# A change to a kernel

A Trainium2 kernel in Tile for eight cores. Each change is traced through the code before it is run; then its result is given, and at the end why.

## The inputs

From the reference program:

~~~python
D_MODEL = 1024
BATCH = 1
SEQ = 256
DEPTH = 1
CHUNK = 64
SB_BLOCK = 128
SB_HEADS = 8
SB_HEAD_DIM = 64
SB_WIDTH = SB_HEADS * SB_HEAD_DIM
RET_HEADS = 8
RET_QK_DIM = 64
RET_V_DIM = 128
RET_QK_WIDTH = RET_HEADS * RET_QK_DIM
RET_V_WIDTH = RET_HEADS * RET_V_DIM
IN_COLS = 3 * SB_WIDTH + 2 * RET_QK_WIDTH + 2 * RET_V_WIDTH
N_BRANCHES = 2
ROPE_BASE = 10000.0
N_GROUPS = 4
EXPERTS_PER_GROUP = 4
N_EXPERTS = N_GROUPS * EXPERTS_PER_GROUP
TOP_K_IN_GROUP = 2
D_FF_EXPERT = 512
EPS = 1e-6
kernel_name = "hybrid_stickbreak_retention_hmoe"
_drawn_inputs = setup_float32
def setup_float32(seed: int = 0) -> dict:
    key = jax.random.key(0)
    ks = jax.random.split(key, 20)
    f32 = jnp.float32
    def w(k, shape, fan_in):
        return jax.random.normal(k, shape, f32) * (fan_in ** -0.5)
    def gain(k, shape):
        return 1.0 + 0.02 * jax.random.normal(k, shape, f32)
    L = DEPTH
    return {
        "x": jax.random.normal(ks[0], (BATCH, SEQ, D_MODEL), f32),
        "norm_mix_g": gain(ks[1], (L, D_MODEL)),
        "w_in": w(ks[2], (L, D_MODEL, IN_COLS), D_MODEL),
        "w_gate": w(ks[3], (L, D_MODEL, N_BRANCHES * D_MODEL), D_MODEL),
        "b_gate": 0.02 * jax.random.normal(ks[4], (L, N_BRANCHES * D_MODEL), f32),
        "w_sb_out": w(ks[5], (L, SB_WIDTH, D_MODEL), SB_WIDTH),
        "w_ret_out": w(ks[6], (L, RET_V_WIDTH, D_MODEL), RET_V_WIDTH),
        "ret_norm_g": gain(ks[7], (L, RET_V_WIDTH)),
        "w_out": w(ks[8], (L, D_MODEL, D_MODEL), D_MODEL),
        "norm_ffn_g": gain(ks[9], (L, D_MODEL)),
        "w_group_router": w(ks[10], (L, D_MODEL, N_GROUPS), D_MODEL),
        "b_group_router": 0.01 * jax.random.normal(ks[11], (L, N_GROUPS), f32),
        "w_expert_router": w(ks[12], (L, D_MODEL, N_EXPERTS), D_MODEL),
        "b_expert_router": 0.01 * jax.random.normal(ks[13], (L, N_EXPERTS), f32),
        "w_exp_gate": w(ks[14], (L, N_EXPERTS, D_MODEL, D_FF_EXPERT), D_MODEL),
        "w_exp_up": w(ks[15], (L, N_EXPERTS, D_MODEL, D_FF_EXPERT), D_MODEL),
        "w_exp_down": w(ks[16], (L, N_EXPERTS, D_FF_EXPERT, D_MODEL), D_FF_EXPERT),
        "norm_final_g": gain(ks[17], (D_MODEL,)),
    }
def setup_float32(seed=0):
    import zlib
    import numpy as np
    out = dict(_drawn_inputs(seed))
    spreads = {}
    factors = {'b_gate': 4.699,
     'ret_norm_g': 22.508,
     'b_group_router': 32.787,
     'b_expert_router': 28.134,
     'norm_final_g': 8.255,
     'norm_ffn_g': 7.38}
    for name, (base, spread) in spreads.items():
        noise = np.random.default_rng([zlib.crc32(name.encode()), seed]).standard_normal(out[name].shape)
        drawn = base * np.exp(spread * noise) if base else spread * noise
        out[name] = __import__('jax').numpy.asarray(drawn.astype(out[name].dtype))
    for name, factor in factors.items():
        out[name] = (out[name] * factor).astype(out[name].dtype)
    return out
def setup_inputs():
    return {k: jnp.asarray(v).astype(jnp.bfloat16) for k, v in setup_float32(0).items()}
~~~

## The kernel

This version passes the check below. Parts that the changes do not touch are left out, as marked.

~~~python
import ml_dtypes
import numpy as np
import concourse.bass as bass
from concourse import mybir
F32 = mybir.dt.float32
F32R = mybir.dt.float32r
BF16 = mybir.dt.bfloat16
ALU = mybir.AluOpType
ACTF = mybir.ActivationFunctionType
AX = mybir.AxisListType
GROUPS = [list(range(8))]
EPS = 1e-6
# ... lines 13 to 29 left out
def _tables():
# ... lines 31 to 38 left out
    s = np.arange(256)[:, None]
    t = np.arange(256)[None, :]
    dist = np.where(s // 64 <= t // 64, np.abs(t - s), 1e9)
    swap = np.zeros((128, 128))
    for d in range(128):
        swap[d, (d + 64) % 128] = 1.0
    i = np.arange(128)
    b = {
        "nmask": np.where(i[:, None] < i[None, :], 0.0, -1e30),
        "ntri": np.where(i[:, None] >= i[None, :], -1.0, 0.0),
        "swap": swap,
        "dist": np.concatenate([dist[:128, :], dist[128:, 128:]], 1),
    }
    btab, bo = _pack(b, ml_dtypes.bfloat16)
    ident = np.ascontiguousarray(np.eye(128).astype(ml_dtypes.bfloat16))
    lg = np.log(1.0 - 2.0 ** (-5.0 - np.arange(8, dtype=np.float64))).astype(np.float32)
    lgt = np.ascontiguousarray(np.repeat(lg[:, None], 128, 1))
    i = np.arange(128)
    m = {
# ... lines 58 to 63 stand in the diff
    for c in range(8):
        hb[c, :, c % 2] = 1.0
    return ftab, fo, btab, bo, ident, lgt, mtab, mo, np.ascontiguousarray(hb)
def kernel(tc, ins, outs):
    nc = tc.nc
    PSUM = bass.MemoryType.PSUM
    ftab, fo, btab, bo, idt, lgt, mtab, mo, hbt = _tables()
    fdram = nc.inline_tensor(ftab, "ftab")
    bdram = nc.inline_tensor(btab, "btab")
    idram = nc.inline_tensor(idt, "idt")
# ... lines 74 to 93 stand in the diff
        def ld(dst, n, src, off):
            nc.sync.dma_start(w[:, :, dst:dst + n], src[:, :, bass.ds(spid * n + off, n)])
        ld(0, 64, win, 1536)
        ld(64, 64, win, 2048)
        ft = sb.tile([128, ftab.shape[1]], F32, name="ft")
        ld(128, 64, win, 0)
        ld(192, 64, win, 512)
# ... lines 101 to 109 stand in the diff
        nc.sync.dma_start(wrt[:], ins["w_ret_out"][0].rearrange("(h d) c -> d h c", d=128))
        wsb = sb.tile([128, 8, 128], BF16, name="wsb")
        for q in range(2):
            nc.sync.dma_start(wsb[q * 64:q * 64 + 64], ins["w_sb_out"][0].rearrange("(h d) c -> d h c", d=64))
        wof = sb.tile([128, 8, 1024], BF16, name="wof")
        wosrc = ins["w_out"][0].rearrange("(r p) c -> p r c", p=128)
# ... lines 116 to 118 left out
        def ld_out(q):
            nc.sync.dma_start(wof[:, 2 * q:2 * q + 2], wosrc[:, 2 * q:2 * q + 2])
        def ld_exp(u):
            q, k = divmod(u, 3)
            es = slice(q * 2, q * 2 + 2)
            if k == 0:
                nc.sync.dma_start(wg[:, es], ins["w_exp_gate"][0, es].rearrange("e (p j) f -> p e j f", j=8))
            elif k == 1:
                nc.sync.dma_start(wu[:, es], ins["w_exp_up"][0, es].rearrange("e (p j) f -> p e j f", j=8))
# ... lines 128 to 159 stand in the diff
        nc.vector.tensor_copy(gmixf[:], gmix[:])
        xT = sb.tile([128, 8, 256], F32R, name="xT")
        xv = x[:].rearrange("p t (k j) -> p t j k", j=8)
        xp = [bank(q, [128, 2, 256], BF16, name=f"xp{q}") for q in range(4)]
# ... lines 164 to 175 stand in the diff
        wsrc = w[:, :, 0:128].rearrange("p j (s h d) -> p j s h d", s=2, h=2)
# ... lines 177 to 195 stand in the diff
        qkp = bank(4, [128, 256], name="qkp")
        qrp = bank(6, [128, 256], name="qrp")
        feat(qkp[:], 0, 128)
        feat(qrp[:], 832, 128)
        rbp = bank(5, [128, 256], name="rbp")
        nc.tensor.matmul(rbp[:], onesr[:], diag[:].rearrange("p t n -> p (t n)"), start=True, stop=True)
        rb = sb.tile([128, 256], F32, name="rb")
        nc.scalar.copy(rb[:], rbp[:])
        dec = sb.tile([128, 384], F32, name="dec")
        nc.scalar.activation(dec[:], br("dist"), ACTF.Exp, scale=lg[:])
        t1 = sb.tile([128, 256], F32, name="t1")
        nc.vector.tensor_tensor(out=t1[:], in0=qkp[:], in1=fr("cos"), op=ALU.mult)
        t2 = sb.tile([128, 256], F32, name="t2")
        nc.vector.tensor_tensor(out=t2[:], in0=qrp[:], in1=fr("sin"), op=ALU.mult)
# ... lines 210 to 244 stand in the diff
        nc.scalar.activation(za[:], zp[:], ACTF.Abs)
        nc.scalar.activation(za[:], za[:], ACTF.Exp, scale=-1.0)
        nc.scalar.activation(za[:], za[:], ACTF.Ln, bias=1.0)
        tkp = bank(7, [128, 2, 256], name="tkp")
# ... lines 249 to 293 stand in the diff
        yrall = sb.tile([128, 8, 256], F32R, name="yrall", tag="yrhs")
        ld_out(0)
        with tc.collective(replica_groups=GROUPS, shared_outs=[ysall[:], yrall[:]], sems=2) as cc:
            r1, r2 = cc.sems
            i1 = cc.remote_dma_broadcast_einops(ysall[:], yssend[:], remote_sem=r1, repeat="R p f -> S p R f")
            i2 = cc.remote_dma_broadcast_einops(yrall[:], yrsend[:], remote_sem=r2, repeat="R p f -> S p R f")
            gate(wof[0:1, 2, 0:2])
            cc.wait_inc(r1, i1, acquire=[ysall[:]])
            cc.wait_inc(r2, i2, acquire=[yrall[:]])
# ... lines 303 to 305 left out
        nc.vector.tensor_copy(wr[:, :, 576:704], w[:, :, 576:704])
        nc.scalar.copy(wr[:, :, 704:832], w[:, :, 704:832])
        gp = bank(3, [128, 2, 256], name="gp")
        for s in range(2):
            feat(gp[:, s, :], 576 + s * 128, 128)
        gt = sb.tile([128, 2, 256], F32, name="gt", tag="sqgt")
# ... lines 312 to 355 stand in the diff
                nc.tensor.matmul(sbp[q][:], wsb[q * 64:q * 64 + 64, r, :], ysall[q * 64:q * 64 + 64, r, :], start=r == 0, stop=r == 7)
        rtp = bank(6, [128, 256], name="rtp")
# ... lines 358 to 362 left out
        for q in range(2):
            qs = slice(q * 128, q * 128 + 128)
            nc.vector.tensor_tensor(out=m1[:, qs], in0=sbp[q][:], in1=gt[:, 0, qs], op=ALU.mult)
        nc.vector.tensor_tensor(out=m2[:], in0=rtp[:], in1=gt[:, 1, :], op=ALU.mult)
        nc.vector.tensor_tensor(out=mix[:], in0=m1[:], in1=m2[:], op=ALU.add)
# ... lines 368 to 371 left out
        mall = sb.tile([128, 8, 64], BF16, name="mall")
        with tc.collective(replica_groups=GROUPS, shared_outs=[mall[:]], shared_ins=[msend[:]], sems=1) as cc:
            (recv,) = cc.sems
# ... lines 375 to 418 stand in the diff
        goff = sb.tile([32, 4], F32, name="goff")
        nc.vector.tensor_scalar(out=goff[:], in0=lo[:, 0:4], scalar1=gm[:], scalar2=-1e30, op0=ALU.is_lt, op1=ALU.mult)
        msk = sb.tile([32, 4, 4], F32, name="msk")
        nc.vector.tensor_tensor(out=msk[:], in0=lo[:, 4:20].rearrange("p (g e) -> p g e", g=4), in1=goff[:].unsqueeze(2).to_broadcast([32, 4, 4]), op=ALU.add)
# ... lines 423 to 426 left out
        nc.vector.tensor_scalar(out=nv1[:], in0=top[:, 0:1], scalar1=-1.0, scalar2=None, op0=ALU.mult)
        ee = sb.tile([32, 16], F32, name="ee")
        nc.scalar.activation(ee[:], mskf, ACTF.Exp, bias=nv1[:])
        cmb = sb.tile([32, 16], F32, name="cmb")
        s2 = sb.tile([32, 1], F32, name="s2")
        nc.vector.scalar_tensor_tensor(out=cmb[:], in0=mskf, scalar=top[:, 1:2], in1=ee[:], op0=ALU.is_ge, op1=ALU.mult, accum_out=s2[:])
# ... lines 433 to 453 stand in the diff
        nc.vector.scalar_tensor_tensor(out=own[:], in0=ctok[:, :, 8:16], scalar=hb[:, 1:2], in1=owt[:], op0=ALU.mult, op1=ALU.add)
        gmx = sb.tile([128, 2, 2], F32, name="gmx")
        nc.vector.tensor_reduce(out=gmx[:], in_=own[:].rearrange("p i (g e) -> p i g e", g=2), axis=AX.X, op=ALU.max)
        ind = sb.tile([128, 2, 2], BF16, name="ind")
# ... lines 458 to 465 stand in the diff
        nc.tensor.matmul(cump[:, 4:6], onesb[:], ind[:, 0, :], start=False, stop=False, skip_group_check=True)
        nc.tensor.matmul(cump[:, 4:6], onesb[:], ind[:, 1, :], start=False, stop=True, skip_group_check=True)
        slot = sb.tile([128, 2, 2], F32, name="slot")
        nc.vector.tensor_tensor(out=slot[:].rearrange("p i g -> p (i g)"), in0=cump[:, 0:4], in1=nind[:].rearrange("p i g -> p (i g)"), op=ALU.add)
# ... lines 470 to 476 stand in the diff
                for g in range(2):
                    nc.vector.tensor_scalar(out=P[:, i, g, :], in0=mr(it), scalar1=slot[:, i, g:g + 1], scalar2=None, op0=ALU.is_equal)
            hs = sb.tile([128, 8, 2, 128], BF16, name="hs", tag="yrhs")
            for b in range(4):
                gp_ = bank(b, [128, 2, 256], name="gp_")
                for k in range(2):
                    c = 2 * b + k
                    for i in range(2):
                        nc.tensor.matmul(gp_[:, k, :], htok[:, i, c * 128:c * 128 + 128], P[:, i, :, :].rearrange("p g n -> p (g n)"), start=i == 0, stop=i == 1)
                dst = hs[:, 2 * b:2 * b + 2].rearrange("p c g n -> p c (g n)")
                if b % 2:
                    nc.scalar.copy(dst, gp_[:])
# ... lines 489 to 495 stand in the diff
                        e = 4 * b + k
                        nc.tensor.matmul(cbp[:, k, :], own[:, i, e:e + 1].to_broadcast([128, 128]), P[:, i, b, :], start=i == 0, stop=i == 1)
                nc.scalar.copy(cb[:, 4 * b:4 * b + 4, :], cbp[:])
            ysb = sb.tile([128, 2, 1024], BF16, name="ysb", tag="wys")
            PT = sb.tile([128, 2, 256], BF16, name="PT")
            hid = [None] * 8
            yT = {}
            yg = {}
            def down(e):
                g = e // 4
                if e % 4 == 0:
                    yg[g] = [bank(2 * g + h_, [128, 512], name=f"yg{g}{h_}") for h_ in range(2)]
                for h_ in range(2):
                    nc.tensor.matmul(yg[g][h_][:], hid[e][:], wd[:, e, h_ * 512:h_ * 512 + 512], start=e % 4 == 0, stop=e % 4 == 3)
                if e % 4 == 3:
# ... lines 511 to 522 stand in the diff
                    gu = bank(4 + e % 2, [128, 2, 128], name="gu")
# ... lines 524 to 535 stand in the diff
                        for i in range(2):
                            nc.tensor.transpose(ptp[:, g, i, :], P[:, i, g, :], identb)
                    nc.vector.tensor_copy(PT[:].rearrange("p g (i t) -> p g i t", i=2), ptp[:])
                if e > 0:
                    down(e - 1)
# ... lines 541 to 591 stand in the diff
~~~

## The check

Each version is built for the chip and then run in the instruction-level simulator with its race detector on. The run must end, and the outputs must be finite and agree with the reference within bounds. A version can fail by a data race, a semaphore race, a deadlock, NaN or inf, wrong values, a read of memory that it has not written, or a refusal by the build. The simulator fills memory that was never written with NaN and refuses most reads of bytes that still belong to an earlier tile. Tile gives a tile its slot at its first write; tiles of one tag take their slots in the order in which the code first writes them, while other ready work may be reordered; a deadlock over slots is found when the kernel is built.

## Change 1, to the kernel above

~~~diff
--- before.py
+++ after.py
@@ -58,6 +58,7 @@
         "tri": np.where(i[:, None] < i[None, :], 1.0, 0.0),
         "iota0": np.repeat(i[None, :], 128, 0),
         "iota1": np.repeat(i[None, :] + 128, 128, 0),
+        "bsum": np.where((i[:, None] % 16 == i[None, :] % 16) & (i[:, None] // 64 == i[None, :] // 64), 1.0, 0.0),
     }
     mtab, mo = _pack(m, ml_dtypes.bfloat16)
     hb = np.zeros((8, 128, 2), np.float32)
@@ -74,20 +75,20 @@
     mdram = nc.inline_tensor(mtab, "mtab")
     hdram = nc.inline_tensor(hbt, "hbt")
     ldram = nc.inline_tensor(lgt, "lgt")
-    ACT, DVE, PE, SP = (mybir.EngineType.Activation, mybir.EngineType.DVE, mybir.EngineType.PE, mybir.EngineType.SP)
-    with tc.tile_pool(name="sb", bufs=1) as sb, tc.tile_pool(name="ps", bufs=1, space=PSUM) as ps, tc.manual_schedule(engines={ACT, DVE, PE, SP}):
+    ACT, DVE, PE, SP, POOL = (mybir.EngineType.Activation, mybir.EngineType.DVE, mybir.EngineType.PE, mybir.EngineType.SP, mybir.EngineType.Pool)
+    with tc.tile_pool(name="sb", bufs=1) as sb, tc.tile_pool(name="ps", bufs=1, space=PSUM) as ps, tc.manual_schedule(engines={ACT, DVE, PE, SP, POOL}):
         def bank(i, shape, dt=F32, name=None):
             return ps.tile(shape, dt, tag=f"b{i}", name=name)
+        spid = nc.sync.partition_id()
         x = sb.tile([128, 2, 1024], BF16, name="x", tag="xh")
-        nc.sync.dma_start(x[:, 0, :], ins["x"][0, 0:128, :])
         identt = sb.tile([128, 128], BF16, name="identt")
+        nc.scalar.dma_start(x[:, 0, :], ins["x"][0, 0:128, :])
         nc.scalar.dma_start(identt[:], idram[:, :])
-        nc.sync.dma_start(x[:, 1, :], ins["x"][0, 128:256, :])
+        nc.scalar.dma_start(x[:, 1, :], ins["x"][0, 128:256, :])
         identb = identt[:]
         nc.scalar.preload_act_table_set(LNEXP)
         gmix = sb.tile([128, 8], BF16, name="gmix")
-        nc.scalar.dma_start(gmix[:], ins["norm_mix_g"][0].rearrange("(p j) -> p j", j=8))
-        spid = nc.sync.partition_id()
+        nc.gpsimd.dma_start(gmix[:], ins["norm_mix_g"][0].rearrange("(p j) -> p j", j=8))
         w = sb.tile([128, 8, 832], BF16, name="w", tag="wys")
         win = ins["w_in"][0].rearrange("(p j) c -> p j c", j=8)
         wga = ins["w_gate"][0].rearrange("(p j) c -> p j c", j=8)
@@ -101,9 +102,9 @@
         nc.sync.dma_start(ft[:], fdram[:, :])
         bt = sb.tile([128, btab.shape[1]], BF16, name="bt")
         nc.sync.dma_start(bt[:], bdram[:, :])
+        ld(320, 128, win, 2560)
+        ld(256, 64, win, 1024)
         ld(448, 128, win, 3584)
-        ld(256, 64, win, 1024)
-        ld(320, 128, win, 2560)
         ld(576, 128, wga, 0)
         ld(704, 128, wga, 1024)
         wrt = sb.tile([128, 8, 128], BF16, name="wrt")
@@ -128,32 +129,37 @@
             else:
                 nc.sync.dma_start(wd[:, es], ins["w_exp_down"][0, es].rearrange("e f n -> f e n"))
         def gate(ap):
-            tc.keep_in_program_order(nc.gpsimd.memset(ap, 0.0))
-        ones = sb.tile([128, 128], F32, name="ones")
-        nc.gpsimd.memset(ones[:], 1.0)
-        onesr = sb.tile([128, 128], F32R, name="onesr")
-        nc.gpsimd.tensor_copy(onesr[:], ones[:])
-        epst = sb.tile([128, 1], F32, name="epst")
-        nc.vector.memset(epst[:], EPS)
-        warm = sb.tile([128, 256], BF16, name="warm")
-        nc.vector.memset(warm[:], 0.0)
-        nones = sb.tile([128, 128], BF16, name="nones")
-        nc.vector.memset(nones[:], -1.0)
+            nc.gpsimd.memset(ap, 0.0)
         gpid = nc.gpsimd.partition_id()
         lg = sb.tile([128, 1], F32, name="lg")
         nc.gpsimd.dma_start(lg[:], ldram[bass.ds(gpid, 1), :].rearrange("a p -> p a"))
         gro = sb.tile([128, 1], BF16, name="gro")
         nc.gpsimd.dma_start(gro[:], ins["ret_norm_g"][0, bass.ds(gpid * 128, 128)].rearrange("(p a) -> p a", a=1))
-        onesm = sb.tile([128, 128], F32R, name="onesm")
+        bg = sb.tile([128, 2], BF16, name="bg")
+        for sec in range(2):
+            nc.gpsimd.dma_start(bg[:, sec:sec + 1], ins["b_gate"][0, bass.ds(gpid * 128 + sec * 1024, 128)].rearrange("(p a) -> p a", a=1))
+        warm = sb.tile([128, 512], BF16, name="warm")
+        nc.vector.memset(warm[:], 0.0)
+        epst = sb.tile([128, 1], F32, name="epst")
+        nc.vector.memset(epst[:], EPS)
+        ones = sb.tile([128, 128], F32, name="ones")
+        nc.vector.memset(ones[:], 1.0)
+        onesr = sb.tile([128, 128], F32R, name="onesr")
+        nc.vector.tensor_copy(onesr[:], ones[:])
         onesv = sb.tile([128, 128], F32R, name="onesv")
         nc.vector.tensor_scalar(out=onesv[:], in0=ones[:], scalar1=1.0 / 128, scalar2=None, op0=ALU.mult)
-        nc.vector.tensor_scalar(out=onesm[:], in0=ones[:], scalar1=1.0 / 1024, scalar2=None, op0=ALU.mult)
+        nones = sb.tile([128, 128], BF16, name="nones")
+        nc.vector.memset(nones[:], -1.0)
+        onesb = sb.tile([128, 128], BF16, name="onesb")
+        nc.vector.memset(onesb[:], 1.0)
+        def keep_warm(b, n):
+            wup = bank(b, [128, 512], name="wup")
+            for _ in range(n):
+                nc.tensor.matmul(wup[:], warm[:, 0:128], warm[:], start=True, stop=True)
         fr = lambda k: ft[:, fo[k][0]:fo[k][1]]
         br = lambda k: bt[:, bo[k][0]:bo[k][1]]
         mr = lambda k: mt[:, mo[k][0]:mo[k][1]]
-        wup = bank(7, [128, 256], name="wup")
-        for i in range(14):
-            nc.tensor.matmul(wup[:], warm[:, 0:128], warm[:], start=True, stop=True)
+        keep_warm(7, 5)
         sqs = sb.tile([128, 1024], BF16, name="sqs", tag="sqgt")
         ss = sb.tile([128, 2], F32, name="ss")
         gmixf = sb.tile([128, 8], F32, name="gmixf")
@@ -164,12 +170,13 @@
         for t in range(2):
             for j in range(8):
                 nc.tensor.transpose(xp[j // 2][:, j % 2, t * 128:(t + 1) * 128], xv[:, t, j, :], identb)
-        nc.scalar.activation(sqs[:], x[:, 0, :], ACTF.Square, accum_out=ss[:, 0:1])
-        for q in range(3):
+        for t in range(2):
+            nc.scalar.activation(sqs[:], x[:, t, :], ACTF.Square, accum_out=ss[:, t:t + 1])
+        for q in range(2):
             nc.vector.tensor_tensor(out=xT[:, 2 * q:2 * q + 2, :], in0=xp[q][:], in1=gmixf[:, 2 * q:2 * q + 2].unsqueeze(2).to_broadcast([128, 2, 256]), op=ALU.mult)
-        for j in range(2):
-            nc.scalar.activation(xT[:, 6 + j, :], xp[3][:, j, :], ACTF.Copy, scale=gmixf[:, 6 + j:7 + j])
-        nc.scalar.activation(sqs[:], x[:, 1, :], ACTF.Square, accum_out=ss[:, 1:2])
+        nc.vector.tensor_scalar(out=xT[:, 4, :], in0=xp[2][:, 0, :], scalar1=gmixf[:, 4:5], scalar2=None, op0=ALU.mult)
+        for j in range(5, 8):
+            nc.scalar.activation(xT[:, j, :], xp[j // 2][:, j % 2, :], ACTF.Copy, scale=gmixf[:, j:j + 1])
         rstd = sb.tile([128, 2], F32, name="rstd")
         rstd2 = sb.tile([128, 2], F32, name="rstd2")
         wr = sb.tile([128, 8, 960], F32R, name="wr", tag="big")
@@ -177,19 +184,37 @@
         wdst = wr[:, :, 832:960].rearrange("p j (s h d) -> p j s h d", s=2, h=2)
         for s in range(2):
             nc.vector.tensor_copy(wr[:, :, s * 64:s * 64 + 64], w[:, :, s * 64:s * 64 + 64])
-        for s in range(2):
-            nc.gpsimd.tensor_copy(wdst[:, :, s, 1, :], wsrc[:, :, s, 0, :])
-            nc.scalar.activation(wdst[:, :, s, 0, :], wsrc[:, :, s, 1, :], ACTF.Copy, scale=-1.0)
-        swapr = sb.tile([128, 128], F32R, name="swapr")
-        nc.gpsimd.tensor_copy(swapr[:], br("swap"))
         nc.scalar.activation(rstd[:], ss[:], ACTF.Ln, scale=1.0 / 1024, bias=epst[:])
         nc.scalar.activation(rstd2[:], rstd[:], ACTF.Exp, scale=-1.0)
         nc.scalar.activation(rstd[:], rstd[:], ACTF.Exp, scale=-0.5)
+        for s in range(2):
+            nc.vector.tensor_copy(wdst[:, :, s, 1, :], wsrc[:, :, s, 0, :])
+            nc.scalar.activation(wdst[:, :, s, 0, :], wsrc[:, :, s, 1, :], ACTF.Copy, scale=-1.0)
         diag = sb.tile([128, 2, 128], F32R, name="diag")
         for t in range(2):
             nc.vector.tensor_scalar(out=diag[:, t, :], in0=identb, scalar1=rstd[:, t:t + 1], scalar2=None, op0=ALU.mult)
         nc.scalar.activation(wr[:, :, 128:192], w[:, :, 128:192], ACTF.Copy, scale=0.125)
         nc.vector.tensor_copy(wr[:, :, 192:256], w[:, :, 192:256])
+        swapr = sb.tile([128, 128], F32R, name="swapr")
+        nc.gpsimd.tensor_copy(swapr[:], br("swap"))
+        xo = sb.tile([32, 1024], BF16, name="xo")
+        nc.gpsimd.dma_start(xo[:], ins["x"][0, bass.ds(gpid * 32, 32), :])
+        gffn = sb.tile([128, 8], BF16, name="gffn")
+        nc.gpsimd.dma_start(gffn[:], ins["norm_ffn_g"][0].rearrange("(p j) -> p j", j=8))
+        wrb = sb.tile([128, 8, 20], BF16, name="wrb")
+        nc.gpsimd.dma_start(wrb[:, :, 0:4], ins["w_group_router"][0].rearrange("(p j) c -> p j c", j=8))
+        nc.gpsimd.dma_start(wrb[:, :, 4:20], ins["w_expert_router"][0].rearrange("(p j) c -> p j c", j=8))
+        rbb = sb.tile([32, 20], BF16, name="rbb")
+        nc.gpsimd.dma_start(rbb[:, 0:4], ins["b_group_router"][0:1, :].partition_broadcast(32))
+        nc.gpsimd.dma_start(rbb[:, 4:20], ins["b_expert_router"][0:1, :].partition_broadcast(32))
+        grof = sb.tile([128, 1], F32, name="grof")
+        nc.gpsimd.tensor_copy(grof[:], gro[:])
+        bgf = sb.tile([128, 2], F32, name="bgf")
+        nc.gpsimd.tensor_copy(bgf[:], bg[:])
+        wrf = sb.tile([128, 8, 20], F32, name="wrf")
+        nc.gpsimd.tensor_copy(wrf[:], wrb[:])
+        gffnf = sb.tile([128, 8], F32, name="gffnf")
+        nc.gpsimd.tensor_copy(gffnf[:], gffn[:])
         def feat(out, lo, n):
             for j in range(8):
                 nc.tensor.matmul(out, wr[:, j, lo:lo + n], xT[:, j, :], start=j == 0, stop=j == 7)
@@ -210,35 +235,28 @@
         qkr = sb.tile([128, 256], F32R, name="qkr")
         nc.vector.tensor_tensor(out=qkr[:], in0=t1[:], in1=t2[:], op=ALU.add)
         decr = sb.tile([128, 384], F32, name="decr")
-        nc.gpsimd.tensor_tensor(out=decr[:, 0:256], in0=dec[:, 0:256], in1=rb[:], op=ALU.mult)
-        nc.gpsimd.tensor_tensor(out=decr[:, 256:384], in0=dec[:, 256:384], in1=rb[:, 128:256], op=ALU.mult)
         skp = bank(0, [64, 2, 256], name="skp")
         feat(skp[:, 0, :], 128, 64)
-        feat(skp[:, 1, :], 192, 64)
         swp = bank(1, [128, 256], name="swp")
         nc.tensor.matmul(swp[:], swapr[:], qkr[:], start=True, stop=True)
+        feat(skp[:, 1, :], 192, 64)
         krs = sb.tile([64, 256], F32R, name="krs")
         nc.scalar.copy(krs[:], swp[0:64, :])
-        nc.vector.tensor_copy(wr[:, :, 448:512], w[:, :, 448:512])
-        nc.scalar.copy(wr[:, :, 512:576], w[:, :, 512:576])
-        sk = sb.tile([64, 2, 256], BF16, name="sk")
-        nc.vector.tensor_tensor(out=sk[:], in0=skp[:], in1=rb[0:64, :].unsqueeze(1).to_broadcast([64, 2, 256]), op=ALU.mult)
-        rgp = bank(3, [128, 256], name="rgp")
-        feat(rgp[:], 448, 128)
+        nc.vector.tensor_tensor(out=decr[:, 0:256], in0=dec[:, 0:256], in1=rb[:], op=ALU.mult)
+        nc.vector.tensor_tensor(out=decr[:, 256:384], in0=dec[:, 256:384], in1=rb[:, 128:256], op=ALU.mult)
         scp = bank(4, [128, 384], name="scp")
         nc.tensor.matmul(scp[:, 0:256], krs[:, 0:128], qkr[0:64, :], start=True, stop=True)
         nc.tensor.matmul(scp[:, 256:384], krs[:, 128:256], qkr[0:64, 128:256], start=True, stop=True)
+        sk = sb.tile([64, 2, 256], BF16, name="sk")
+        nc.vector.tensor_tensor(out=sk[:], in0=skp[:], in1=rb[0:64, :].unsqueeze(1).to_broadcast([64, 2, 256]), op=ALU.mult)
+        nc.vector.tensor_copy(wr[:, :, 320:384], w[:, :, 320:384])
+        nc.scalar.copy(wr[:, :, 384:448], w[:, :, 384:448])
+        nc.vector.tensor_copy(wr[:, :, 256:320], w[:, :, 256:320])
         zp = bank(2, [128, 384], name="zp")
         nc.tensor.matmul(zp[:, 0:256], sk[:, 1, 0:128], sk[:, 0, :], start=True, stop=False, skip_group_check=True)
         nc.tensor.matmul(zp[:, 256:384], sk[:, 1, 128:256], sk[:, 0, 128:256], start=False, stop=False, skip_group_check=True)
         nc.tensor.matmul(zp[:, 0:128], identb, br("nmask"), start=False, stop=False, skip_group_check=True)
         nc.tensor.matmul(zp[:, 256:384], identb, br("nmask"), start=False, stop=True, skip_group_check=True)
-        nc.vector.tensor_copy(wr[:, :, 256:320], w[:, :, 256:320])
-        nc.vector.tensor_copy(wr[:, :, 320:448], w[:, :, 320:448])
-        rgs = sb.tile([128, 256], F32, name="rgs")
-        nc.vector.tensor_tensor(out=rgs[:], in0=rgp[:], in1=rb[:], op=ALU.mult)
-        rgc = sb.tile([128, 256], F32, name="rgc")
-        nc.vector.tensor_scalar(out=rgc[:], in0=rgs[:], scalar1=-80.0, scalar2=None, op0=ALU.max)
         sT = sb.tile([128, 384], F32R, name="sT")
         nc.vector.tensor_tensor(out=sT[:], in0=scp[:], in1=decr[:], op=ALU.mult)
         za = sb.tile([128, 384], F32, name="za")
@@ -249,45 +267,51 @@
         for t in range(2):
             for j in range(8):
                 nc.tensor.matmul(tkp[:, t, :], xT[:, j, t * 128:(t + 1) * 128], wr[:, j, 192:448], start=j == 0, stop=j == 7)
-        nc.scalar.activation(rgc[:], rgc[:], ACTF.Exp, scale=-1.0)
-        nc.scalar.activation(rgc[:], rgc[:], ACTF.Ln, bias=1.0)
         spt = sb.tile([128, 384], BF16, name="spt")
         nc.vector.scalar_tensor_tensor(out=spt[:], in0=zp[:], scalar=0.0, in1=za[:], op0=ALU.max, op1=ALU.add)
-        nc.scalar.activation(rgc[:], rgc[:], ACTF.Exp, scale=-1.0)
+        nc.vector.tensor_copy(wr[:, :, 448:512], w[:, :, 448:512])
+        nc.scalar.copy(wr[:, :, 512:576], w[:, :, 512:576])
         vr = sb.tile([128, 2, 128], F32R, name="vr")
         vs = sb.tile([128, 2, 64], BF16, name="vs")
-        grof = sb.tile([128, 1], F32, name="grof")
-        nc.gpsimd.tensor_copy(grof[:], gro[:])
         sil = sb.tile([128, 256], F32, name="sil")
-        nc.scalar.activation(vr[:, 0, :], tkp[:, 0, 128:256], ACTF.Copy, scale=rstd2[:, 0:1])
-        nc.vector.tensor_scalar(out=vr[:, 1, :], in0=tkp[:, 1, 128:256], scalar1=rstd2[:, 1:2], scalar2=None, op0=ALU.mult)
-        nc.vector.scalar_tensor_tensor(out=sil[:], in0=rgs[:], scalar=grof[:], in1=rgc[:], op0=ALU.mult, op1=ALU.mult)
+        rgp = bank(3, [128, 256], name="rgp")
+        nc.tensor.matmul(zp[:, :], br("ntri"), spt[:], start=False, stop=False, skip_group_check=True)
+        nc.tensor.matmul(zp[:, 128:256], nones[:], spt[:, 256:384], start=False, stop=True, skip_group_check=True)
+        feat(rgp[:], 448, 128)
+        nc.vector.tensor_scalar(out=vr[:, 0, :], in0=tkp[:, 0, 128:256], scalar1=rstd2[:, 0:1], scalar2=None, op0=ALU.mult)
+        nc.scalar.activation(vr[:, 1, :], tkp[:, 1, 128:256], ACTF.Copy, scale=rstd2[:, 1:2])
+        wt = sb.tile([128, 384], BF16, name="wt")
+        nc.scalar.activation(wt[:], zp[:], ACTF.Exp)
         for t in range(2):
             nc.vector.tensor_scalar(out=vs[:, t, :], in0=tkp[:, t, 64:128], scalar1=rstd[:, t:t + 1], scalar2=None, op0=ALU.mult)
-        nc.tensor.matmul(zp[:, :], br("ntri"), spt[:], start=False, stop=False, skip_group_check=True)
-        nc.tensor.matmul(zp[:, 128:256], nones[:], spt[:, 256:384], start=False, stop=True, skip_group_check=True)
         yp = bank(5, [128, 256], name="yp")
         nc.tensor.matmul(yp[:], vr[:, 0, :], sT[:, 0:256], start=True, stop=False, skip_group_check=True)
         nc.tensor.matmul(yp[:, 128:256], vr[:, 1, :], sT[:, 256:384], start=False, stop=True, skip_group_check=True)
-        wt = sb.tile([128, 384], BF16, name="wt")
-        ysq = sb.tile([128, 256], F32R, name="ysq")
-        nc.scalar.activation(ysq[:], yp[:], ACTF.Square)
-        nc.scalar.activation(wt[:], zp[:], ACTF.Exp)
-        yu = sb.tile([128, 256], F32, name="yu")
-        nc.vector.tensor_tensor(out=yu[:], in0=yp[:], in1=sil[:], op=ALU.mult)
-        msp = bank(6, [128, 256], name="msp")
-        nc.tensor.matmul(msp[:], onesv[:], ysq[:], start=True, stop=True)
-        ysc = sb.tile([128, 256], F32, name="ysc")
-        nc.scalar.activation(ysc[:], msp[:], ACTF.Ln, bias=epst[:])
-        nc.scalar.activation(ysc[:], ysc[:], ACTF.Exp, scale=-0.5)
         ysp = bank(0, [128, 128], name="ysp")
         ysp2 = bank(1, [128, 128], name="ysp2")
         nc.tensor.matmul(ysp[0:64, :], vs[:, 0, :], wt[:, 0:128], start=True, stop=True)
         nc.tensor.matmul(ysp2[64:128, :], vs[:, 0, :], wt[:, 128:256], start=True, stop=False)
         nc.tensor.matmul(ysp2[64:128, :], vs[:, 1, :], wt[:, 256:384], start=False, stop=True)
+        ysq = sb.tile([128, 256], F32R, name="ysq")
+        nc.scalar.activation(ysq[:], yp[:], ACTF.Square)
+        rgs = sb.tile([128, 256], F32, name="rgs")
+        nc.vector.tensor_tensor(out=rgs[:], in0=rgp[:], in1=rb[:], op=ALU.mult)
+        rgc = sb.tile([128, 256], F32, name="rgc")
+        nc.vector.tensor_scalar(out=rgc[:], in0=rgs[:], scalar1=-80.0, scalar2=None, op0=ALU.max)
+        nc.scalar.activation(rgc[:], rgc[:], ACTF.Exp, scale=-1.0)
+        nc.scalar.activation(rgc[:], rgc[:], ACTF.Ln, bias=1.0)
+        nc.scalar.activation(rgc[:], rgc[:], ACTF.Exp, scale=-1.0)
+        msp = bank(6, [128, 256], name="msp")
+        nc.tensor.matmul(msp[:], onesv[:], ysq[:], start=True, stop=True)
         yssend = sb.tile([128, 128], BF16, name="yssend")
         nc.vector.tensor_copy(yssend[0:64, :], ysp[0:64, :])
         nc.vector.tensor_copy(yssend[64:128, :], ysp2[64:128, :])
+        ysc = sb.tile([128, 256], F32, name="ysc")
+        nc.scalar.activation(ysc[:], msp[:], ACTF.Ln, bias=epst[:])
+        nc.scalar.activation(ysc[:], ysc[:], ACTF.Exp, scale=-0.5)
+        yu = sb.tile([128, 256], F32, name="yu")
+        nc.vector.scalar_tensor_tensor(out=sil[:], in0=rgs[:], scalar=grof[:], in1=rgc[:], op0=ALU.mult, op1=ALU.mult)
+        nc.vector.tensor_tensor(out=yu[:], in0=yp[:], in1=sil[:], op=ALU.mult)
         yrsend = sb.tile([128, 256], F32R, name="yrsend")
         nc.vector.tensor_tensor(out=yrsend[:], in0=yu[:], in1=ysc[:], op=ALU.mult)
         ysall = sb.tile([128, 8, 128], BF16, name="ysall")
@@ -312,44 +336,23 @@
         wrtr = sb.tile([128, 8, 128], F32R, name="wrtr")
         nc.vector.tensor_copy(wrtr[:], wrt[:])
         nc.vector.tensor_tensor(out=gt[:], in0=gp[:], in1=rb[:].unsqueeze(1).to_broadcast([128, 2, 256]), op=ALU.mult)
-        bg = sb.tile([128, 2], BF16, name="bg")
-        for sec in range(2):
-            nc.gpsimd.dma_start(bg[:, sec:sec + 1], ins["b_gate"][0, bass.ds(gpid * 128 + sec * 1024, 128)].rearrange("(p a) -> p a", a=1))
-        xo = sb.tile([32, 1024], BF16, name="xo")
-        nc.gpsimd.dma_start(xo[:], ins["x"][0, bass.ds(gpid * 32, 32), :])
-        gffn = sb.tile([128, 8], BF16, name="gffn")
-        nc.gpsimd.dma_start(gffn[:], ins["norm_ffn_g"][0].rearrange("(p j) -> p j", j=8))
-        gfin = sb.tile([128, 8], BF16, name="gfin")
-        nc.gpsimd.dma_start(gfin[:], ins["norm_final_g"].rearrange("(p j) -> p j", j=8))
-        wrb = sb.tile([128, 8, 20], BF16, name="wrb")
-        nc.gpsimd.dma_start(wrb[:, :, 0:4], ins["w_group_router"][0].rearrange("(p j) c -> p j c", j=8))
-        nc.gpsimd.dma_start(wrb[:, :, 4:20], ins["w_expert_router"][0].rearrange("(p j) c -> p j c", j=8))
-        rbb = sb.tile([32, 20], BF16, name="rbb")
-        nc.gpsimd.dma_start(rbb[:, 0:4], ins["b_group_router"][0:1, :].partition_broadcast(32))
-        nc.gpsimd.dma_start(rbb[:, 4:20], ins["b_expert_router"][0:1, :].partition_broadcast(32))
         mt = sb.tile([128, mtab.shape[1]], BF16, name="mt")
         nc.gpsimd.dma_start(mt[:], mdram[:, :])
         hb = sb.tile([128, 2], F32, name="hb")
         nc.gpsimd.dma_start(hb[:], hdram[bass.ds(gpid, 1), :, :].rearrange("a p k -> p (a k)"))
-        bgf = sb.tile([128, 2], F32, name="bgf")
-        nc.gpsimd.tensor_copy(bgf[:], bg[:])
+        idf = sb.tile([128, 128], F32, name="idf")
+        nc.gpsimd.tensor_copy(idf[:], identb)
         for s in range(2):
             nc.vector.tensor_scalar(out=gt[:, s, :], in0=gt[:, s, :], scalar1=bgf[:, s:s + 1], scalar2=-80.0, op0=ALU.add, op1=ALU.max)
         nc.scalar.activation(gt[:], gt[:], ACTF.Exp, scale=-1.0)
         nc.scalar.activation(gt[:], gt[:], ACTF.Ln, bias=1.0)
         nc.scalar.activation(gt[:], gt[:], ACTF.Exp, scale=-1.0)
-        idf = sb.tile([32, 32], F32, name="idf")
-        nc.gpsimd.tensor_copy(idf[:], identt[0:32, 0:32])
         xop = bank(7, [128, 8, 32], BF16, name="xop")
         xov = xo[:].rearrange("t (k j) -> t j k", j=8)
         for j in range(8):
             nc.tensor.transpose(xop[:, j, :], xov[:, j, :], identb[0:32, 0:32])
-        xoT = sb.tile([128, 8, 32], F32, name="xoT")
+        xoT = sb.tile([128, 8, 32], BF16, name="xoT")
         nc.scalar.copy(xoT[:], xop[:])
-        wrf = sb.tile([128, 8, 20], F32, name="wrf")
-        nc.gpsimd.tensor_copy(wrf[:], wrb[:])
-        gffnf = sb.tile([128, 8], F32, name="gffnf")
-        nc.gpsimd.tensor_copy(gffnf[:], gffn[:])
         sbp = [bank(2 - q, [128, 128], name=f"sbp{q}") for q in range(2)]
         for r in range(8):
             for q in range(2):
@@ -375,44 +378,46 @@
             inc = cc.remote_dma_broadcast_einops(mall[:], msend[:].rearrange("p s v t -> p s (v t)"), remote_sem=recv, rearrange="R P S F -> S P R F")
             gate(wu[0:1, 0, 0, 0:2])
             cc.wait_inc(recv, inc, acquire=[mall[:]], acquire_for_writing=[msend[:]])
+        gfb = sb.tile([128, 256], BF16, name="gfb")
+        for k in range(8):
+            nc.gpsimd.dma_start(gfb[k * 16:k * 16 + 16, :], ins["norm_final_g"].rearrange("(a k) -> a k", a=4)[k % 4:k % 4 + 1, :].partition_broadcast(16))
+        bsum = sb.tile([128, 128], F32, name="bsum")
+        nc.gpsimd.tensor_copy(bsum[:], mr("bsum"))
         for u in range(1, 6):
             ld_exp(u)
-        hp = bank(4, [128, 8, 2, 32], name="hp")
+        keep_warm(5, 8)
+        hp = bank(4, [128, 8, 32], name="hp")
+        nc.tensor.matmul(hp[:].rearrange("p c t -> p (c t)"), identb, xoT[:].rearrange("p c t -> p (c t)"), start=True, stop=False, skip_group_check=True)
         for c in range(8):
             for r in range(8):
-                nc.tensor.matmul(hp[:, c].rearrange("p v t -> p (v t)"), wof[:, r, :].rearrange("p (k j) -> p j k", j=8)[:, c, :], mall[:, r, :], start=r == 0, stop=r == 7)
-        h = sb.tile([128, 8, 32], F32, name="h")
-        hf_ = h[:].rearrange("p c t -> p (c t)")
-        nc.vector.tensor_tensor(out=h[:], in0=hp[:, :, 0, :], in1=xoT[:], op=ALU.add)
-        nc.vector.tensor_tensor(out=h[:], in0=h[:], in1=hp[:, :, 1, :], op=ALU.add)
-        hsq = sb.tile([128, 8, 32], F32R, name="hsq")
-        nc.scalar.activation(hsq[:], h[:], ACTF.Square)
-        ssp = bank(5, [128, 32], name="ssp")
-        for c in range(8):
-            nc.tensor.matmul(ssp[:], onesm[:], hsq[:, c, :], start=c == 0, stop=c == 7)
-        hrst = sb.tile([128, 32], F32, name="hrst")
-        nc.scalar.activation(hrst[:], ssp[:], ACTF.Ln, scale=1.0, bias=epst[:])
-        nc.scalar.activation(hrst[:], hrst[:], ACTF.Exp, scale=-0.5)
+                for v in range(2):
+                    nc.tensor.matmul(hp[:, c, :], wof[:, r, :].rearrange("p (k j) -> p j k", j=8)[:, c, :], mall[:, r, v * 32:v * 32 + 32], start=False, stop=r == 7, skip_group_check=True)
         hg = sb.tile([128, 8, 32], F32, name="hg")
-        nc.vector.tensor_tensor(out=hg[:], in0=h[:], in1=gffnf[:].unsqueeze(2).to_broadcast([128, 8, 32]), op=ALU.mult)
-        hn = sb.tile([128, 8, 32], F32, name="hn")
-        nc.vector.tensor_tensor(out=hn[:], in0=hg[:], in1=hrst[:].unsqueeze(1).to_broadcast([128, 8, 32]), op=ALU.mult)
-        hsnd = sb.tile([128, 8, 32], BF16, name="hsnd")
-        nc.scalar.copy(hsnd[:], hn[:])
+        nc.vector.tensor_tensor(out=hg[:], in0=hp[:], in1=gffnf[:].unsqueeze(2).to_broadcast([128, 8, 32]), op=ALU.mult)
+        hsq = sb.tile([128, 8, 32], F32, name="hsq")
+        nc.scalar.activation(hsq[:], hp[:], ACTF.Square)
+        hgb = sb.tile([128, 8, 32], BF16, name="hgb")
+        nc.scalar.copy(hgb[:], hg[:])
         lgp = bank(6, [32, 20], name="lgp")
         for c in range(8):
-            nc.tensor.matmul(lgp[:], hn[:, c, :], wrf[:, c, :], start=c == 0, stop=c == 7)
+            nc.tensor.matmul(lgp[:], hg[:, c, :], wrf[:, c, :], start=c == 0, stop=c == 7)
+        ssp = bank(5, [32, 1], name="ssp")
+        for c in range(8):
+            nc.tensor.matmul(ssp[:], hsq[:, c, :], ones[:, 0:1], start=c == 0, stop=c == 7)
         htp = bank(7, [32, 8, 128], BF16, name="htp")
         for c in range(8):
-            nc.tensor.transpose(htp[:, c, :], hsnd[:, c, :], identb)
-        hts = sb.tile([32, 1024], BF16, name="hts")
+            nc.tensor.transpose(htp[:, c, :], hgb[:, c, :], identb)
+        hrst = sb.tile([32, 1], F32, name="hrst")
+        nc.scalar.activation(hrst[:], ssp[:], ACTF.Ln, scale=1.0 / 1024, bias=epst[0:32, :])
+        nc.scalar.activation(hrst[:], hrst[:], ACTF.Exp, scale=-0.5)
         lo = sb.tile([32, 20], F32, name="lo")
-        nc.vector.tensor_tensor(out=lo[:], in0=lgp[:], in1=rbb[:], op=ALU.add)
+        nc.vector.scalar_tensor_tensor(out=lo[:], in0=lgp[:], scalar=hrst[:], in1=rbb[:], op0=ALU.mult, op1=ALU.add)
+        hts = sb.tile([32, 8, 128], BF16, name="hts")
+        nc.scalar.activation(hts[:], htp[:], ACTF.Copy, scale=hrst[:])
         gm = sb.tile([32, 1], F32, name="gm")
         nc.vector.tensor_reduce(out=gm[:], in_=lo[:, 0:4], axis=AX.X, op=ALU.max)
         ngm = sb.tile([32, 1], F32, name="ngm")
         nc.vector.tensor_scalar(out=ngm[:], in0=gm[:], scalar1=-1.0, scalar2=None, op0=ALU.mult)
-        nc.scalar.copy(hts[:].rearrange("t (c k) -> t c k", c=8), htp[:])
         ge = sb.tile([32, 4], F32, name="ge")
         gs = sb.tile([32, 1], F32, name="gs")
         nc.scalar.activation(ge[:], lo[:, 0:4], ACTF.Exp, bias=ngm[:], accum_out=gs[:])
@@ -433,21 +438,33 @@
         den = sb.tile([32, 1], F32, name="den")
         nc.vector.tensor_tensor(out=den[:], in0=s2[:], in1=gs[:], op=ALU.mult)
         nc.vector.reciprocal(den[:], den[:])
-        nc.vector.tensor_scalar(out=cmb[:], in0=cmb[:], scalar1=den[:], scalar2=None, op0=ALU.mult)
         cmbb = sb.tile([32, 16], BF16, name="cmbb")
-        nc.vector.tensor_copy(cmbb[:], cmb[:])
+        nc.vector.tensor_scalar(out=cmbb[:], in0=cmb[:], scalar1=den[:], scalar2=None, op0=ALU.mult)
         nc.scalar.preload_act_table_set("silu_and_others")
         htok = sb.tile([128, 2, 1024], BF16, name="htok", tag="xh")
         ctok = sb.tile([128, 2, 16], BF16, name="ctok")
         with tc.collective(replica_groups=GROUPS, shared_outs=[htok[:], ctok[:]], sems=2) as cc:
             r1, r2 = cc.sems
-            inc1 = cc.remote_dma_broadcast_einops(htok[:], hts[:], remote_sem=r1, repeat="R (i p) f -> S (R p) i f", sizes={"i": 2})
+            inc1 = cc.remote_dma_broadcast_einops(htok[:], hts[:].rearrange("t c k -> t (c k)"), remote_sem=r1, repeat="R (i p) f -> S (R p) i f", sizes={"i": 2})
             inc2 = cc.remote_dma_broadcast_einops(ctok[:], cmbb[:], remote_sem=r2, repeat="R (i p) f -> S (R p) i f", sizes={"i": 2})
             gate(wg[0:1, 4, 0, 0:2])
             cc.wait_inc(r1, inc1, acquire=[htok[:]])
             cc.wait_inc(r2, inc2, acquire=[ctok[:]])
         for u in range(6, 12):
             ld_exp(u)
+        h = sb.tile([128, 8, 32], F32, name="h")
+        nc.scalar.copy(h[:], hp[:])
+        htm = sb.tile([32, 1024], F32, name="htm")
+        for b in range(2):
+            hmp = bank(b, [32, 4, 128], name="hmp")
+            for k in range(4):
+                nc.tensor.transpose(hmp[:, k, :], h[:, 4 * b + k, :], idf[:])
+            nc.scalar.copy(htm[:].rearrange("t (k j) -> t j k", j=8)[:, 4 * b:4 * b + 4, :], hmp[:])
+        keep_warm(2, 8)
+        hres = sb.tile([128, 256], F32, name="hres")
+        for k in range(8):
+            i, q = divmod(k, 4)
+            nc.gpsimd.dma_start(hres[k * 16:k * 16 + 16, :], htm[i * 16:i * 16 + 16, q * 256:q * 256 + 256])
         own = sb.tile([128, 2, 8], BF16, name="own")
         owt = sb.tile([128, 2, 8], F32, name="owt")
         nc.vector.tensor_scalar(out=owt[:], in0=ctok[:, :, 0:8], scalar1=hb[:, 0:1], scalar2=None, op0=ALU.mult)
@@ -458,8 +475,6 @@
         nc.vector.tensor_scalar(out=ind[:], in0=gmx[:], scalar1=0.0, scalar2=None, op0=ALU.is_gt)
         nind = sb.tile([128, 2, 2], F32, name="nind")
         nc.vector.tensor_scalar(out=nind[:], in0=gmx[:], scalar1=0.0, scalar2=1000.0, op0=ALU.is_le, op1=ALU.mult)
-        onesb = sb.tile([128, 128], BF16, name="onesb")
-        nc.gpsimd.memset(onesb[:], 1.0)
         cump = bank(6, [128, 6], name="cump")
         nc.tensor.matmul(cump[:, 0:4], mr("tri"), ind[:].rearrange("p i g -> p (i g)"), start=True, stop=False, skip_group_check=True)
         nc.tensor.matmul(cump[:, 2:4], onesb[:], ind[:, 0, :], start=False, stop=True, skip_group_check=True)
@@ -470,7 +485,8 @@
         cnt = sb.tile([128, 2], F32, name="cnt")
         nc.scalar.copy(cnt[:], cump[:, 4:6])
         ovf = sb.tile([1, 1], mybir.dt.int32, name="ovf")
-        ysend = sb.tile([128, 8, 8, 2, 16], BF16, name="ysend")
+        over = []
+        ysend = sb.tile([128, 2, 1024], BF16, name="ysend")
         def moe_pass(it, first):
             P = sb.tile([128, 2, 2, 128], BF16, name="P")
             for i in range(2):
@@ -489,7 +505,7 @@
                 else:
                     nc.vector.tensor_copy(dst, gp_[:])
             cb = sb.tile([128, 8, 128], BF16, name="cb")
-            for b in range(2):
+            def combine(b):
                 cbp = bank(6 + b, [128, 4, 128], name="cbp")
                 for k in range(4):
                     for i in range(2):
@@ -511,12 +527,11 @@
                     nc.vector.tensor_copy(ysb[:, g, 0:512], yg[g][0][:])
                     nc.scalar.copy(ysb[:, g, 512:1024], yg[g][1][:])
             def unperm(g):
-                yv = ysb[:, g, :].rearrange("p (k j) -> p j k", j=8)
-                for q in range(4):
-                    if g == 0:
-                        yT[q] = bank((6, 7, 0, 1)[q], [128, 2, 2, 8, 16], name=f"yT{q}")
-                    for k in range(2):
-                        nc.tensor.matmul(yT[q][:, k].rearrange("p i r t -> p (i r t)"), yv[:, 2 * q + k, :], PT[:, g, :], start=(g == 0 and k == 0), stop=g == 1, skip_group_check=True)
+                for i in range(2):
+                    for h_ in range(2):
+                        if g == 0:
+                            yT[i, h_] = bank((6, 7, 0, 1)[2 * i + h_], [128, 512], name=f"yT{i}{h_}")
+                        nc.tensor.matmul(yT[i, h_][:], PT[:, g, i * 128:i * 128 + 128], ysb[:, g, h_ * 512:h_ * 512 + 512], start=g == 0, stop=g == 1)
             for e in range(9):
                 if e < 8:
                     g = e // 4
@@ -524,12 +539,19 @@
                     for u, wt_ in enumerate((wg, wu)):
                         for c in range(8):
                             nc.tensor.matmul(gu[:, u, :], wt_[:, e, c, :], hs[:, c, g, :], start=c == 0, stop=c == 7)
+                    if e < 2:
+                        combine(e)
                     sl = sb.tile([128, 128], F32, name="sl", tag="sl", bufs=2)
                     nc.scalar.activation(sl[:], gu[:, 0, :], ACTF.Silu)
                     pu = sb.tile([128, 128], F32, name="pu", tag="pu", bufs=2)
                     nc.vector.tensor_tensor(out=pu[:], in0=gu[:, 1, :], in1=sl[:], op=ALU.mult)
                     hid[e] = sb.tile([128, 128], BF16, name="hd", tag="hd", bufs=3)
                     nc.vector.tensor_tensor(out=hid[e][:], in0=pu[:], in1=cb[:, e, :], op=ALU.mult)
+                if e == 4 and first:
+                    nc.vector.tensor_scalar(out=cnt[:], in0=cnt[:], scalar1=128.5, scalar2=None, op0=ALU.is_gt)
+                    nc.vector.tensor_tensor(out=ovf[:], in0=cnt[0:1, 0:1], in1=cnt[0:1, 1:2], op=ALU.max)
+                if e == 6 and first:
+                    over.append(nc.values_load(ovf[0:1, 0:1], min_val=0, max_val=1))
                 if e == 2:
                     ptp = bank(6, [128, 2, 2, 128], BF16, name="ptp")
                     for g in range(2):
@@ -541,51 +563,43 @@
                 if e == 6:
                     unperm(0)
             unperm(1)
-            for q in range(4):
-                for k in range(2):
-                    src = yT[q][:, k].rearrange("p i r t -> p r i t")
-                    dst = ysend[:, :, 2 * q + k]
+            for i in range(2):
+                for h_ in range(2):
+                    dst = ysend[:, i, h_ * 512:h_ * 512 + 512]
                     if not first:
-                        nc.vector.tensor_tensor(out=dst, in0=src, in1=dst, op=ALU.add)
-                    elif q % 2:
-                        nc.scalar.copy(dst, src)
+                        nc.vector.tensor_tensor(out=dst, in0=yT[i, h_][:], in1=dst, op=ALU.add)
+                    elif h_:
+                        nc.scalar.copy(dst, yT[i, h_][:])
                     else:
-                        nc.vector.tensor_copy(dst, src)
+                        nc.vector.tensor_copy(dst, yT[i, h_][:])
         moe_pass("iota0", True)
-        nc.vector.tensor_scalar(out=cnt[:], in0=cnt[:], scalar1=128.5, scalar2=None, op0=ALU.is_gt)
-        nc.vector.tensor_tensor(out=ovf[:], in0=cnt[0:1, 0:1], in1=cnt[0:1, 1:2], op=ALU.max)
-        over = nc.values_load(ovf[0:1, 0:1], min_val=0, max_val=1)
-        with tc.If(over > 0):
+        with tc.If(over[0] > 0):
             moe_pass("iota1", False)
         nc.scalar.preload_act_table_set(LNEXP)
         yred = sb.tile([128, 256], BF16, name="yred")
         with tc.collective(replica_groups=GROUPS, shared_outs=[yred[:]], shared_ins=[ysend[:]], sems=1) as cc:
             (recv,) = cc.sems
-            inc = cc.remote_dma_broadcast_einops(yred[:], ysend[:].rearrange("p s c i t -> p s (c i t)"), remote_sem=recv, reduce="R p S f -> S p f", op=ALU.add)
+            inc = cc.remote_dma_broadcast_einops(yred[:], ysend[:].rearrange("p i n -> p (i n)"), remote_sem=recv, reduce="R (S p) (k f) -> S (k p) f", sizes={"k": 8}, op=ALU.add)
             cc.wait_inc(recv, inc, acquire=[yred[:]], acquire_for_writing=[ysend[:]])
-        o = sb.tile([128, 8, 32], F32, name="o")
-        of_ = o[:].rearrange("p c t -> p (c t)")
-        nc.vector.tensor_tensor(out=of_, in0=hf_, in1=yred[:], op=ALU.add)
-        osq = sb.tile([128, 8, 32], F32R, name="osq")
-        nc.scalar.activation(osq[:], o[:], ACTF.Square)
-        osp = bank(4, [128, 32], name="osp")
-        for c in range(8):
-            nc.tensor.matmul(osp[:], onesm[:], osq[:, c, :], start=c == 0, stop=c == 7)
-        orst = sb.tile([128, 32], F32, name="orst")
-        nc.scalar.activation(orst[:], osp[:], ACTF.Ln, scale=1.0, bias=epst[:])
+        o = sb.tile([128, 256], F32, name="o")
+        nc.vector.tensor_tensor(out=o[:], in0=hres[:], in1=yred[:], op=ALU.add)
+        osq = sb.tile([128, 256], BF16, name="osq")
+        oss = sb.tile([128, 1], F32, name="oss")
+        nc.scalar.activation(osq[:], o[:], ACTF.Square, accum_out=oss[:])
+        og = sb.tile([128, 256], F32, name="og")
+        nc.vector.tensor_tensor(out=og[:], in0=o[:], in1=gfb[:], op=ALU.mult)
+        osp = bank(4, [128, 1], name="osp")
+        nc.tensor.matmul(osp[:], bsum[:], oss[:], start=True, stop=True)
+        orst = sb.tile([128, 1], F32, name="orst")
+        nc.scalar.activation(orst[:], osp[:], ACTF.Ln, scale=1.0 / 1024, bias=epst[:])
         nc.scalar.activation(orst[:], orst[:], ACTF.Exp, scale=-0.5)
-        og = sb.tile([128, 8, 32], F32, name="og")
-        nc.vector.tensor_tensor(out=og[:], in0=o[:], in1=gfin[:].unsqueeze(2).to_broadcast([128, 8, 32]), op=ALU.mult)
-        ob = sb.tile([128, 8, 32], BF16, name="ob")
-        nc.vector.tensor_tensor(out=ob[:], in0=og[:], in1=orst[:].unsqueeze(1).to_broadcast([128, 8, 32]), op=ALU.mult)
-        otp = bank(5, [32, 8, 128], BF16, name="otp")
-        for c in range(8):
-            nc.tensor.transpose(otp[:, c, :], ob[:, c, :], identb)
-        fo_ = sb.tile([32, 1024], BF16, name="fo_")
-        nc.vector.tensor_copy(fo_[:].rearrange("t (k j) -> t j k", j=8), otp[:])
-        fall = sb.tile([32, 8, 1024], BF16, name="fall", tag="big")
+        ob = sb.tile([128, 256], BF16, name="ob")
+        nc.vector.tensor_scalar(out=ob[:], in0=og[:], scalar1=orst[:], scalar2=None, op0=ALU.mult)
+        fall = sb.tile([128, 2, 1024], BF16, name="fall", tag="big")
         with tc.collective(replica_groups=GROUPS, shared_outs=[fall[:]], sems=1) as cc:
             (recv,) = cc.sems
-            inc = cc.remote_dma_broadcast_einops(fall[:], fo_[:], remote_sem=recv, repeat="R p f -> S p R f")
+            inc = cc.remote_dma_broadcast_einops(fall[:].rearrange("p i (q f) -> p (i q) f", q=4), ob[:], remote_sem=recv, repeat="R (k p) f -> S (R p) k f", sizes={"k": 8})
             cc.wait_inc(recv, inc, acquire=[fall[:]])
-        nc.sync.dma_start(outs[0][0].rearrange("(r t) n -> t r n", t=32), fall[:])
+        ov = outs[0][0].rearrange("(r i t) n -> i r t n", i=2, t=16)
+        for i in range(2):
+            (nc.scalar if i else nc.sync).dma_start(ov[i], fall[:, i, :])
~~~

### Trace

1. Inventory, in diff order.
 - Table `bsum` joins `mtab`.
 - POOL joins `manual_schedule`; `x` loads move to the ACT queue and `gmix` to POOL.
 - Loads into `w` are reordered.
 - `gate` loses its order wrapper; constants move to DVE; `bg` loads earlier; `onesm` goes; `keep_warm(b, n)` appears.
 - `xT`: the DVE/ACT split changes.
 - Rope weights go to DVE; POOL loads (`xo`, `gffn`, `wrb`, `rbb`) move up.
 - Attention/retention block is reordered (banks 0 to 7).
 - `idf` becomes [128,128]; `xoT` becomes BF16.
 - `gfb` and `bsum` tiles appear; `hp` in bank 4 is [128,8,32]; the norm becomes a [32,1] factor.
 - `hres`/`htm` through banks 0 and 1; `keep_warm(2, 8)`.
 - `combine(b)` moves into the expert loop; `yT` is token-major; `values_load` moves to e == 6.
 - Reduction, final norm, gather and output take a (k p) layout.

2. `w`, `wr`, `xT`. Destinations 320:448, 256:320 and 448:576 keep their sources. `tkp` reads `wr[:, j, 192:448]`: 192:256 is written early, then 320:384, 384:448 and 256:320, all printed ahead of it. `feat(rgp[:], 448, 128)` follows both copies of 448:576. For `xT`, j = 0..3 come from q = 0, 1; j = 4 from `xp[2][:, 0, :]`; j = 5 from `xp[2][:, 1]`; j = 6, 7 from `xp[3]`. All eight are covered. DVE and ACT both read bank 2 here, which the Trainium skill's PSUM page calls a collision if simultaneous; they access one tile, and Tile serializes same-bank pairs of two engines.

3. Can the fixed order of five queues form a cycle in the attention block? PE: `zp`, `tkp`, ntri/nones, `rgp`, `yp`, `ysp`, `msp`. ntri needs `spt` (DVE), which needs `za` (ACT), which needs the early `zp`. `rgp` needs the copies after `spt`. ACT: `vr` half, `wt`, `ysq`, then `rgc`, which needs DVE `rgs`; DVE reaches that after `vs` and before `yssend`. `yssend` needs `ysp`, which needs `wt` and `vs`, both earlier. `sil` needs the ACT `rgc` chain; `ysc` needs `msp`, which needs `ysq`. Every edge points backwards in print order.

4. POOL queue: `gmix`, `lg`, `gro`, `bg`, `swapr`, `xo` to `rbb`, converts, gate, `mt`, `hb`, `idf`, gate, `gfb`, `bsum`, gate, `hres`. Each source is produced before its reader. `gate` now rests on POOL being manual, so it stays between send and wait. `gate(wg[0:1, 4, 0, 0:2])` still precedes `ld_exp(6)`, which overwrites those bytes.

5. `hp`. The first matmul covers all 256 columns with `start=True`: `identb` times `xoT` adds the residual, and `x` is already BF16, so nothing is rounded. Then c = 0, r = 0, v = 0 writes `hp[:, 0, :]` with `start=False`: bits set, so it adds. At c = 7, r = 7, v = 1 the same holds. `stop` on both v's has no hardware effect on the skill's PSUM page, and the group check is skipped. 1024 bytes fit one bank. Does another tile take bank 4 before `nc.scalar.copy(h[:], hp[:])`? The next b4 tile is `gu` at e = 0, printed afterwards.

6. Norm as factor. `ssp` [32,1] sums `hsq` over c against `ones[:, 0:1]`, both F32. `hrst` uses scale 1/1024. `lo` is `lgp*hrst + rbb`; `hts` is `htp*hrst`, per token on partitions. Logits and tokens match the old math up to rounding. `htp` is 8*128*2 = 2048 bytes, one bank.

7. `keep_warm`: bank 5 after `yp` and before `ssp`; bank 2 after `sbp[0]` and before `gp_`; [128,512] F32 is one bank; `warm` is memset to 512 columns. No reader.

8. Residual layout. `hmp` is 4*128*4 = 2048 bytes; `idf` is F32 [128,128], matching `h`. `htm` column k*8+j gets feature p = k, j: natural order. `hres` for k = 5: i = 1, q = 1, rows 80..95 take tokens 16..31, columns 256..511.

9. Expert loop. `combine(0)` at e = 0 fills `cb` 0..3, and `combine(1)` at e = 1 fills 4..7, each before its use by `hid`. Bank 6: `cump`, read by `slot` and `cnt`, then `cbp`, `ptp` (e = 2), `yT[0, 0]` (e = 6). Banks 0 and 1: `yg[0]` is copied out after `down(3)` at e = 4, then `yT[1, *]`. Does `unperm` have right operands? `PT[:, g, i*128:...]` is slot by token, `ysb` slot by column, so the output is token by column, one bank, summed over g. Right.

10. `over`: at e == 4 DVE writes `ovf`; at e == 6 it is loaded, before the `If`. `cnt` was copied before the pass. The second pass skips both. The list holds one value.

11. Reduction. `htok[R*16+p, i]` holds token i*16+p of core R, so `ysend` partition S*16+p belongs to core S. "R (S p) (k f) -> S (k p) f" with k = (i,q) gives `yred[k*16+p]`, equal to `hres`. Its destination steps partitions with k; the Trainium skill warns of that in a non-leading SBUF dim of a DMA. The gather already passing splits (i p) of a source the same way, so the helper decomposes partition groups there; the destination side rests on the helper, whose body is not printed.

12. Final norm. `bsum[i, j]` is 1 where i%16 and i//64 agree: the four q's of one token. Row 80 sums 64+0, 80, 96, 112. `gfb` row k*16 holds slice k%4. Output: `fall[R*16+p, i, q*256+f]` is token R*32+i*16+p; `ov[i]` is r, t, n = [8,16,1024] against [128,1024]: same 131072 elements in the same order. Whether the builder wants equal ranks is not stated.

13. Space: about +4 KiB `htm`, +1 `hres`, +2 small; minus `fo_` 2, `hn` 1, and others; net about 2.5 KiB. `fall` shrinks within "big". Growth is small.

14. Weighing. No certain fault emerged. The riskiest accesses are the (k p) reduction destination and the rank of `ov[i]`; the index arithmetic of steps 11 and 12 agrees. The riskiest PSUM access is late-read `hp`, closed by `gu` coming afterwards. The forecast is a pass, the residual doubt being a build refusal.

Verdict before the run: it passes the check (chance of passing: 77 in 100).

### Result

The version passed the check.

## Why change 1 passed

A near version read memory that it had not written, or went out of bounds:

~~~text
concourse.bass_interp.WorkerFailure: Worker process crashed during simulation: 1 (exit code 1), 2 (exit code 1), 3 (exit code 1), 4 (exit code 1), 5 (exit code 1), 6 (exit code 1), 7 (exit code 1), 8 (exit code 1)
Worker 1 raised RuntimeError: Attempt to read data for sbuf tensor cb_801 (id: 117) accessed memory that's uninitialized
(The other workers' errors are in this exception's `raised`, and on stderr.)
~~~

From that version to this one:

~~~diff
--- before.py
+++ after.py
@@ -540,4 +540,6 @@
                         for c in range(8):
                             nc.tensor.matmul(gu[:, u, :], wt_[:, e, c, :], hs[:, c, g, :], start=c == 0, stop=c == 7)
+                    if e < 2:
+                        combine(e)
                     sl = sb.tile([128, 128], F32, name="sl", tag="sl", bufs=2)
                     nc.scalar.activation(sl[:], gu[:, 0, :], ACTF.Silu)
@@ -546,6 +548,4 @@
                     hid[e] = sb.tile([128, 128], BF16, name="hd", tag="hd", bufs=3)
                     nc.vector.tensor_tensor(out=hid[e][:], in0=pu[:], in1=cb[:, e, :], op=ALU.mult)
-                if e < 2:
-                    combine(e)
                 if e == 4 and first:
                     nc.vector.tensor_scalar(out=cnt[:], in0=cnt[:], scalar1=128.5, scalar2=None, op0=ALU.is_gt)
~~~

The near version broke at the producer of `cb`. The tile is written only inside `combine`, by `nc.scalar.copy(cb[:, 4 * b:4 * b + 4, :], cbp[:])`, which fills four experts per call. It is read by `nc.vector.tensor_tensor(out=hid[e][:], in0=pu[:], in1=cb[:, e, :], op=ALU.mult)`.

In this version `if e < 2:` / `combine(e)` stands before that read in the same trip. At e = 0 the copy fills `cb` 0 to 3 and expert 0 is then read; at e = 1 it fills 4 to 7, and expert 1 is read from the first group. Experts 2 to 7 find their columns written.

The near version called `combine(e)` after the `hid[e]` line. At e = 0 the read of `cb[:, 0, :]` then came before any write in the code, so Tile had no earlier write for it to wait on. The message says just that: tensor `cb_801` "accessed memory that's uninitialized", in worker 1; all eight workers exited with code 1, but the errors of the other seven are not printed. The trip that failed is not named; by the code it is e = 0, since from e = 1 on the columns read are already in the program's past.

The deciding rule, which the message bears out: in straight code Tile by itself makes no read wait for a write that stands later in the code.

On a chip. No chip run of this version is shown, and a pass in the simulator leaves that open.

The trace in hindsight. Step 9 decided it: "each before its use by `hid`" is right, and is what the near version breaks at e = 0. Step 13 holds: its "+2 small" is about the sum of `gfb`, `bsum` and the `warm` growth (512 bytes each), the `idf` growth (384) and the new columns of `mt` (256); `ysend` stays 4096 bytes, and with every tile in the diff counted the net is about 2.4 KiB per partition. Step 11 rested on a guess about the unprinted helper; the pass settles that the (k p) reduction layout and, from step 12, the [8,16,1024] output against [128,1024] are accepted and right in the simulator. The pass also settles the cycle question of step 3.

To carry over. When a producer helper is moved from its own loop into the consumer's loop, check at the first trip that the call stands before the first read of the tile, and that each later trip's columns are filled by then.
